# A change to a kernel

A Trainium2 kernel in raw Bass. Each change is traced through the code before it is run; then its result is given, and at the end why.

## The inputs

From the reference program:

~~~python
D_MODEL = 2048
BATCH = 1
SEQ = 256
DEPTH = 1
HEAD_DIM = 128
NSA_HEADS = 8
NSA_KV_HEADS = 2
CMP_LEN = 32
CMP_STRIDE = 16
CMP_HIDDEN = 2 * HEAD_DIM
SEL_BLOCK = 64
SEL_TOP_N = 16
NSA_WINDOW = 512
NSA_Q_CHUNK = 64
SWA_HEADS = 8
SWA_KV_HEADS = 2
SWA_WINDOW = 128
MOBA_HEADS = 8
MOBA_KV_HEADS = 2
MOBA_BLOCK = 256
MOBA_TOP_K = 3
MOBA_Q_CHUNK = 16
BAND_BLOCK = 128
N_BUCKETS = 32
BUCKET_MAX_DIST = 128
TOTAL_HEADS = NSA_HEADS + SWA_HEADS + MOBA_HEADS
N_BRANCHES = 3
MIX_WIDTH = NSA_HEADS * HEAD_DIM
D_FF = 4 * D_MODEL
RMS_EPS = 1e-6
NEG_INF = -1e30
FORCE_SCORE = 1e30
TINY = 1e-30
SPLIT_POINTS = tuple(int(v) for v in np.cumsum(SPLIT_SIZES)[:-1])
D_IN = sum(SPLIT_SIZES)
MEM_LEN = 256
EPS = 1e-6
POOL_WINDOWS = (2, 4, 8, 16)
POOL_GROUP_DIM = D_MODEL // 8
POOL_DIM = POOL_GROUP_DIM * len(POOL_WINDOWS)
HGRN_DK = 128
HGRN_DV = 128
HGRN_HEADS = D_MODEL // 256
HGRN_DIM = HGRN_HEADS * HGRN_DK
MIX_DIM = POOL_DIM + HGRN_DIM
IN_DIM = POOL_DIM + 4 * HGRN_DIM
def setup_inputs(seed=0):
    out = dict(first_inputs(seed))
    for name, value in second_inputs(seed + 1).items():
        if name != "x":
            out[name + "_2"] = value
    return out
def setup_inputs(seed=0):
    import zlib
    import numpy as np
    out = dict(_drawn_inputs(seed))
    spreads = {}
    factors = {'cmp_pos': 2.849,
     'swa_sinks': 8.0,
     'norm_mix': 7.232,
     'pool_scale_2': 3.863,
     'hgrn_norm_2': 8.0,
     'norm_xattn_2': 6.613,
     'norm_mem_2': 4.675,
     'norm_final_2': 7.973,
     'norm_mlp': 3.277,
     'norm_ffn_2': 8.0}
    for name, (base, spread) in spreads.items():
        noise = np.random.default_rng([zlib.crc32(name.encode()), seed]).standard_normal(out[name].shape)
        drawn = base * np.exp(spread * noise) if base else spread * noise
        out[name] = jnp.asarray(drawn.astype(out[name].dtype))
    for name, factor in factors.items():
        out[name] = (out[name] * factor).astype(out[name].dtype)
    return out
~~~

## The kernel

This version passes the check below. Parts that the changes do not touch are left out, as marked.

~~~python
from contextlib import ExitStack, contextmanager
import itertools
import math
import numpy as np
import concourse.bass as bass
from concourse import mybir
from concourse.alu_op_type import AluOpType as ALU
F32 = mybir.dt.float32
F32R = mybir.dt.float32r
U32 = mybir.dt.uint32
I32 = mybir.dt.int32
ACT = mybir.ActivationFunctionType
AX = mybir.AxisListType
ENG = mybir.EngineType
P = 128
D = 2048
S = 256
NH = S // P
DK = D // P
# ... lines 20 to 29 left out
N_EXP = 16
HALF = P // 2
# ... lines 32 to 36 left out
class Count:
    loop = None
    def __init__(self, ctx, nc, name, start=1):
        self.h, self.name, self.n, self.used = ctx.enter_context(nc.semaphore(name)), name, start, 0
        if start:
            nc.gpsimd.sem_inc(self.h, start)
    def now(self):
        if Count.loop and Count.loop[1].get(self.name):
            it, per = Count.loop
            return it * per[self.name] + (self.n + self.used)
        return self.n + self.used
    def inc(self, instruction, by=1):
        instruction.then_inc(self.h, by)
        if Count.loop:
            assert self.name in Count.loop[1], self.name
            self.used += by
        else:
            self.n += by
        return self.now()
class Slots:
    def __init__(self, low, high):
        self.parts = low, high
    def __getitem__(self, key):
        p, k, n = key
        if isinstance(k, slice):
            part = k.start // DK
# ... lines 63 to 65 left out
def build(nc, a, out):
    ctx = ExitStack()
    with ctx:
        def sb(name, shape, dt=F32):
            return ctx.enter_context(nc.sbuf_tensor(name, shape, dt))
# ... lines 71 to 75 left out
        pe, act, dve, pool, sp = nc.tensor, nc.scalar, nc.vector, nc.gpsimd, nc.sync
# ... lines 77 to 79 left out
        X = sb("X", [P, NH, D])
        Y = sb("Y", [P, NH * D])
        IDENT = sb("IDENT", [P, P])
# ... lines 83 to 86 left out
        SMALL = sb("SMALL", [P, 512])
# ... lines 88 to 96 left out
        PS = ctx.enter_context(nc.psum_tensor("PS", [P, 8, 512], F32))
# ... lines 98 to 111 left out
        lo_done = ctx.enter_context(nc.semaphore("lo_done"))
# ... lines 113 to 115 left out
        st = [count(f"st{i}") for i in range(2)]
        s_stage = count("s_stage")
        sw = [count(f"sw{i}", 0) for i in range(3)]
        s_act = count("s_act")
        s_dve = count("s_dve")
# ... lines 121 to 138 left out
        def A(i):
            return s_act.inc(i)
        def V(i):
            return s_dve.inc(i)
# ... lines 143 to 145 left out
        def stream_load(plan, beside):
            b = 0
            for passes, tiles in plan:
                def body(it, base, n=2 * len(tiles)):
                    for k, (w, index) in enumerate(tiles):
# ... lines 151 to 154 left out
                        if first - RAW_SLOTS in plain:
                            sp.wait_ge(pe_done, first - RAW_SLOTS + 2 + HL_SLOTS)
                        else:
                            sp.wait_ge(lo_done, it * n + (RAW_SLOTS + splits(first - RAW_SLOTS + 2)))
                        src = w[bass.ds(index(it), 1)].rearrange("t p n -> p (t n)")
                        sp.dma_start(RAW[:, slot:slot + 2, :].rearrange("p s n -> p (s n)"), src).then_inc(raw_in[slot // 2], 16)
# ... lines 161 to 168 left out
        def stream_experts(plan, ring):
            b = experts
            for passes, tiles in plan:
                n = 2 * len(tiles)
                assert n % WIDE_SLOTS == 0
                for it in range(passes):
                    for k, (w, index) in enumerate(tiles):
                        slot = (b - experts) % WIDE_SLOTS
                        if b - experts < RAW_SLOTS:
                            sp.wait_ge(lo_done, splits(b) + 2)
                        elif b - experts == RAW_SLOTS:
                            sp.wait_ge(pe_done, experts + HL_SLOTS)
                        elif b - experts == OWN_SLOTS:
                            sp.wait_ge(s_pe.h, state["routed"])
                        elif b - experts >= WIDE_SLOTS:
                            sp.wait_ge(lo_done, splits(b) + 2 + RAW_SLOTS - WIDE_SLOTS)
                        src = w[index(it)]
                        sp.dma_start(ring(slot, 2), src).then_inc(wide_in[slot // 2], 16)
# ... lines 187 to 198 left out
        def split(b, it=0, per=0):
# ... lines 200 to 205 left out
            act.activation(r["hi"][:, hl, :], r["raw"](k), ACT.Copy).then_inc(hi_done, 1)
            dve.wait_ge(hi_done, it * per + (splits(b) + 1))
            dve.tensor_tensor(r["lo"][:, hl, :], r["raw"](k), r["hi"][:, hl, :].bitcast(F32), ALU.subtract).then_inc(lo_done, 1)
        class Stage:
# ... lines 210 to 217 left out
            def gemm(self, blocks, kt0, pair, cols=W512, m=P, lhs=None, hooks={}, ready=None, part=None, x=(XH, XL)):
# ... lines 219 to 222 left out
                for j in range(blocks):
                    b = self.base + self.k
                    split(b + lead, self.it, self.per)
                    pe.wait_ge(lo_done, self.it * self.per + (splits(b) + 1 + RAW_SLOTS))
# ... lines 227 to 301 left out
        def scale(q, src, r):
# ... lines 303 to 306 left out
        def rstd(sums, out_, v, n, width):
            dve.tensor_scalar(v, sums, 1.0 / n, EPS, ALU.mult, ALU.add)
            dve.drain()
            rsqrt(out_, v, width)
        def rsqrt(out_, v, width):
# ... lines 312 to 314 left out
            dve.wait_ge(s_act.h, t)
# ... lines 316 to 324 left out
        R1ST, R2ND = SMALL[:, 468:470], SMALL[:, 470:472]
        def square_sums(src, ready=None):
            ss = SMALL[:, 464:466]
            t = V(dve.drain())
# ... lines 329 to 335 left out
            dve.wait_ge(s_act.h, t)
            rstd(ss, R1ST, SMALL[:, 466:468], D, 2)
            act.wait_ge(s_dve.h, V(dve.drain()))
        SUMS = SMALL[:, 448:464].rearrange("p (w h c) -> p w h c", w=2, h=2)
        def column_sums(c, squares=None, ready=None):
            cols = slice(c * 512, (c + 1) * 512)
            if ready is None:
                t = V(dve.drain())
            if c == 0:
                act.activation(SMALL[:, 500:501], IDENT[:, 0:1], ACT.Sqrt)
            if c == 0 and squares is None:
                act.wait_ge(s_lo.h, s_lo.now())
            if ready is None:
                act.wait_ge(s_dve.h, t)
            else:
                act.wait_ge(*ready)
            act.drain()
            for h in range(NH):
                o = PS[:, 6 + h, :] if squares is None else squares[:, h, :]
                ins = act.activation(o, X[:, h, cols], ACT.Square, accum_out=SUMS[:, 0, h, c:c + 1])
            A(ins)
        def factors_of_x(twice=False, for_act=True):
            n = 4 if twice else 2
            ss, v = SMALL[:, 464:464 + n], SMALL[:, 472:472 + n]
            dve.wait_ge(s_act.h, s_act.now())
            dve.tensor_reduce(ss, SMALL[:, 448:448 + 4 * n].rearrange("p (w c) -> p w c", c=4), AX.X, ALU.add)
            dve.drain()
            dve.tensor_scalar(v[:, 0:2], ss[:, 0:2], 1.0 / D, EPS, ALU.mult, ALU.add)
            dve.drain()
            if twice:
                dve.reciprocal(v[:, 2:4], v[:, 0:2])
                dve.drain()
                dve.tensor_tensor(v[:, 2:4], v[:, 2:4], ss[:, 2:4], ALU.mult)
                dve.drain()
                dve.tensor_scalar(v[:, 2:4], v[:, 2:4], 1.0 / D, EPS, ALU.mult, ALU.add)
                dve.drain()
            rsqrt(SMALL[:, 468:468 + n], v, n)
            if twice:
                dve.tensor_tensor(R2ND, R2ND, R1ST, ALU.mult)
            t = V(dve.drain())
            if for_act:
                act.wait_ge(s_dve.h, t)
        def pe_after_both():
            pe.wait_ge(s_dve.h, s_dve.now())
            pe.wait_ge(s_act.h, s_act.now())
        STAGE = work("stage", 0, 2048, 2)
        def store(pair, ready, slot, dst, func=ACT.Copy, r=None):
            act.wait_ge(pe_done, ready)
            act.wait_ge(st[slot].h, st[slot].now())
# ... lines 385 to 411 left out
        def fence():
            marks = [A(act.drain()), V(dve.drain()), T(pe.drain())]
# ... lines 414 to 420 left out
        dve.sem_inc(lo_done, RAW_SLOTS)
        pe.sem_inc(pe_done, HL_SLOTS)
        def input_rows(c):
            t = slice(c * 512, (c + 1) * 512)
            sp.dma_start(X[:, :, t], a["x"][0].rearrange("(h p) n -> p h n", p=P)[:, :, t]).then_inc(x_in[c], 16)
# ... lines 426 to 456 left out
        def gate_weights():
            act.wait_ge(sw[2].h, sw[2].now())
            t = A(act.activation(SWH[:, :], SW, ACT.Copy))
            dve.wait_ge(s_act.h, t)
# ... lines 461 to 482 left out
        def gate_unit(pair, hooks, base=0, it=None):
# ... lines 484 to 506 left out
        def compress_in(w):
# ... lines 508 to 528 left out
            xc_done[w] = V(dve.drain())
# ... lines 530 to 555 left out
        def compress_products(s, w, part):
            bank = 2 + 2 * w
# ... lines 558 to 569 left out
            if part:
                act.wait_ge(pe_done, s.base + s.k + HL_SLOTS)
# ... lines 572 to 586 left out
        def compress_out(w):
            pe.wait_ge(s_act.h, s_act.now())
# ... lines 589 to 611 left out
        def cmp_bias():
# ... lines 613 to 619 left out
            V(dve.drain())
# ... lines 621 to 623 left out
        def cmp_q(g):
            pe.wait_ge(ld[1].h, ld[1].now())
            pe.wait_ge(s_act.h, s_act.now())
# ... lines 627 to 634 left out
        def cmp_logits():
            pe.wait_ge(s_act.h, s_act.now())
# ... lines 637 to 651 left out
        def cmp_softmax():
            act.wait_ge(s_dve.h, s_dve.now())
            t = A(act.activation(CL, CL, ACT.Exp))
            dve.wait_ge(s_act.h, t)
# ... lines 656 to 712 left out
        def attend(n):
# ... lines 714 to 720 left out
            def transposes():
                if nsa:
                    pe.wait_ge(a_nsa.h, 128)
                    pe.wait_ge(s_act.h, state["ready"][0])
# ... lines 725 to 890 left out
        for it in range(2):
            s = Stage()
            for cc in range(2):
# ... lines 894 to 898 left out
                for m in range(3):
# ... lines 900 to 914 left out
                    merged[c] = s_dve.h, V(dve.drain())
# ... lines 916 to 949 left out
        def hidden_T(t):
            pe.wait_ge(s_act.h, t)
# ... lines 952 to 956 left out
        FG = work("fg", 8192, 2048)
# ... lines 958 to 976 left out
        squares = work("squares", 0, 2048).rearrange("p (w h n) -> p w h n", w=2, h=2)
# ... lines 978 to 1046 left out
        def pool_mean(c):
# ... lines 1048 to 1054 left out
            pe.wait_ge(s_act.h, s_act.now())
# ... lines 1056 to 1059 left out
        def pool_mix(c):
            pe.wait_ge(s_act.h, s_act.now())
# ... lines 1062 to 1067 left out
            dve.wait_ge(m_mixH.h, m_mixH.inc(act.activation(XH[:, 16 + c, :], PS[:, 6 + c % 2, 0:S], ACT.Copy, scale=PSC[:, c:c + 1])))
# ... lines 1069 to 1073 left out
        def first_load():
            act.wait_ge(s_pe.h, pool_read)
            for i in range(2):
                act.wait_ge(st[i].h, st[i].now())
# ... lines 1078 to 1100 left out
        V(dve.drain())
        levels = [32, 16, 8, 4, 2, 1, 0, 64, 128]
        q_gates = ld[1].now()
        for g in range(2):
# ... lines 1105 to 1124 left out
            def forget():
                dve.wait_ge(s_act.h, s_act.now())
# ... lines 1127 to 1134 left out
            def log_sum():
                act.wait_ge(s_dve.h, s_dve.now())
                dve.wait_ge(s_act.h, A(act.activation(EE[0], AA, ACT.Ln)))
# ... lines 1138 to 1143 left out
                V(dve.drain())
            def blocks_of(H, *v):
                return [x.rearrange("p (b n) -> p b n", n=2 * H) for x in v]
            def exponents(n):
# ... lines 1148 to 1160 left out
                act.wait_ge(s_dve.h, V(dve.tensor_tensor(ev_[:, :, 0:H], ref, av[:, :, 0:H], ALU.subtract)))
                A(act.activation(e, e, ACT.Exp))
            exp_done = {}
            def factors(n):
# ... lines 1165 to 1168 left out
                dve.wait_ge(s_act.h, exp_done[n])
                dve.tensor_tensor(ev_[:, :, H:2 * H], ev_[:, :, H:2 * H], qv[:, :, H:2 * H], ALU.mult)
                exp_done[n, "f"] = V(dve.tensor_tensor(ev_[:, :, 0:H], ev_[:, :, 0:H], kv[:, :, 0:H], ALU.mult))
            def products(n):
                H = levels[n]
                lft, rgt = (EE[n % 2], EE[n % 2]) if H else (KK, QQ)
                if H:
                    pe.wait_ge(s_dve.h, exp_done[n, "f"])
                b = 4 if n % 2 == 0 else 6
                if n >= 2:
                    pe.wait_ge(s_dve.h, exp_done[n - 2, "m"])
                if H == 128:
                    for i in range(4):
                        mm = pe.matmul(PS[:, b, i * P:(i + 1) * P], lft[:, i * S:i * S + P], rgt[:, i * S + P:(i + 1) * S],
                                       start=True, stop=True)
                else:
                    for i in range(4):
                        for h in range(NH):
                            c = slice(i * S + h * P, i * S + h * P + P)
                            mm = pe.matmul(PS[:, b + h, i * P:(i + 1) * P], lft[:, c], rgt[:, c], start=True, stop=True)
                exp_done[n, "p"] = T(mm)
            def masked(n):
# ... lines 1191 to 1193 left out
                if H == 128:
                    exp_done[n, "m"] = V(dve.tensor_copy(SC[:, :, P:2 * P], PS[:, b, :].rearrange("p (i n) -> p i n", i=4)))
                    return
                mk = MASK[:, {64: 0, 32: 1, 16: 2, 8: 3, 4: 4, 2: 5, 1: 6, 0: 7}[H], :].bitcast(U32).unsqueeze(1).to_broadcast([P, 4, P])
                dve.memset(SMALL[:, 500:501], 0.0)
# ... lines 1199 to 1201 left out
                exp_done[n, "m"] = V(ins)
            def out_products():
                pe.wait_ge(s_dve.h, s_dve.now())
                pe.wait_ge(ld[1].h, ld[1].now())
                for i in range(4):
                    c = slice(i * P, (i + 1) * P)
# ... lines 1208 to 1212 left out
            def out_squares():
                act.wait_ge(s_pe.h, s_pe.now())
                A(act.activation(EE[1], PS[:, 4:6, :].rearrange("p a n -> p (a n)"), ACT.Square))
                act.wait_ge(ld[2].h, ld[2].now())
                A(act.activation(EE[0], qff, ACT.Sigmoid))
            def out_norm():
                dve.wait_ge(s_act.h, s_act.now())
                dve.wait_ge(ld[2].h, ld[2].now())
                dve.tensor_reduce(HS, EE[1].rearrange("p (i n) -> p i n", i=8), AX.X, ALU.add)
                dve.tensor_tensor(EE[0], EE[0], qff, ALU.mult)
                dve.drain()
                rstd(HS, HR, HV, P, 8)
            def out_gate():
                e8 = EE[0].rearrange("p (i n) -> p i n", i=8)
                dve.tensor_tensor(e8, e8, HR.unsqueeze(2).to_broadcast([P, 8, P]), ALU.mult)
                dve.drain()
                dve.tensor_tensor(e8, e8, HG.unsqueeze(1).to_broadcast([P, 8, P]), ALU.mult)
                dve.drain()
                dve.tensor_tensor(HO[:, :, :], PS[:, 4:6, :], EE[0].rearrange("p (h n) -> p h n", h=2), ALU.mult)
                V(dve.drain())
# ... lines 1233 to 1236 left out
            def exps_of(n):
                exponents(n)
                exp_done[n] = s_act.now()
            steps = {0: [transposes, loads], 1: [forget], 2: [log_sum], 4: [lambda: exps_of(0)]}
            for n in range(len(levels)):
# ... lines 1242 to 1246 left out
                steps[k + 1] = [lambda n=n: products(n)]
# ... lines 1248 to 1255 left out
            for u in range(4):
                hooks = {k - 8 * u: (lambda v=v: [f() for f in v]) for k, v in steps.items() if 8 * u <= k < 8 * u + 8}
                store(u % 2, s.gemm(8, 0, u % 2, hooks=hooks), u % 2, cols_of(XKV, g * D + u * 512))
# ... lines 1259 to 1263 left out
        MK, MV = ([work(f"{n}{b}", at_, 1024, 2) for b, at_ in enumerate(o)] for n, o in (("mk", (3072, 0)), ("mv", (4096, 1024))))
# ... lines 1265 to 1269 left out
        M1, M2, M3 = SMALL[:, 0:2], SMALL[:, 2:4], SMALL[:, 4:6]
        XD = float(W512) ** -0.5
        heads = D // W512
# ... lines 1273 to 1283 left out
        def kv_load(u):
# ... lines 1285 to 1287 left out
            for dst, c in ((MK[u % 2], 0), (MV[u % 2], D)):
# ... lines 1289 to 1292 left out
        def cross(u):
            def query(pair, ready):
                act.wait_ge(pe_done, ready)
                act.wait_ge(m_kqT.h, u)
                for h in range(NH):
                    ins = act.activation(MQ[:, h, :], PS[:, 2 * pair + h, :], ACT.Copy, scale=R1ST[:, h:h + 1])
                state["query"] = ev[pair].h, ev[pair].inc(ins)
            def transposes():
# ... lines 1301 to 1304 left out
                for src, bank in ((MK[u % 2], 6), (MQ, 4)):
                    for i in range(4):
                        for h in range(NH):
                            mm = pe.transpose(PS[:, bank + i // 2, (i % 2) * S + h * P:(i % 2) * S + h * P + P],
                                              src[:, h, i * P:(i + 1) * P], IDENT[:, :])
# ... lines 1310 to 1312 left out
                m_qT.inc(act.activation(MQT.rearrange("p i n -> p (i n)"), PS[:, 4:6, :].rearrange("p a n -> p (a n)"), ACT.Copy))
                dve.wait_ge(m_kqT.h, u + 1)
                m_kT.inc(dve.tensor_copy(MKT.rearrange("p i n -> p (i n)"), PS[:, 6:8, :].rearrange("p a n -> p (a n)")))
            def scores():
# ... lines 1317 to 1323 left out
                dve.tensor_reduce(M1, PS[:, 6, :].rearrange("p (h n) -> p h n", h=NH), AX.X, ALU.max)
# ... lines 1325 to 1329 left out
                for h in range(NH):
                    act.activation(MP[:, h, :], PS[:, 6, h * S:(h + 1) * S], ACT.Exp, scale=XD, bias=M1[:, h:h + 1], accum_out=M2[:, h:h + 1])
                m_exp.inc(act.drain())
            def probs_T():
                pe.wait_ge(m_exp.h, u + 1)
                for k in range(2):
                    for h in range(NH):
                        mm = pe.transpose(PS[:, 7, k * S + h * P:k * S + h * P + P], MP[:, h, k * P:(k + 1) * P], IDENT[:, :])
                act.wait_ge(m_pT.h, m_pT.inc(mm))
                act.wait_ge(m_value.h, u)
                m_pTc.inc(act.activation(MPT.rearrange("p k n -> p (k n)"), PS[:, 7, :], ACT.Copy))
# ... lines 1341 to 1360 left out
        def add_head(u, hooks={}, after=None):
            s = Stage()
            pe.wait_ge(s_lo.h, state["hidden", u])
            for c in range(4):
                hk = {k - 2 * c: f for k, f in hooks.items() if 2 * c <= k < 2 * c + 2}
                add_to_x(c % 2, s.gemm(2, 16 + 4 * u, c % 2, hooks=hk), slice(c * 512, (c + 1) * 512))
                if after:
                    after(c)
            s.end()
        TRI, ONES, IOTA = (Y[:, c:c + P] for c in (2304, 2432, 2560))
        SQUARES = Y[:, 0:1024].rearrange("p (h n) -> p h n", h=2)
        RANK = SMALL[:, 40:44]
        RESET = Y[:, 2688:2720]
# ... lines 1374 to 1385 left out
        def router_weights():
            dve.wait_ge(sw[2].h, sw[2].now())
            w = SW[:, 0:DK * 20].rearrange("p (k n) -> p k n", n=20)
            t = V(dve.tensor_tensor(w, w, GAIN[:, 5, :].unsqueeze(2).to_broadcast([P, DK, 20]), ALU.mult))
            act.wait_ge(s_dve.h, t)
            t = A(act.activation(SWH[:, 0:DK * 20], SW[:, 0:DK * 20], ACT.Copy))
            dve.wait_ge(s_act.h, t)
            dve.wait_ge(ld[0].h, ld[0].now())
            dve.tensor_scalar(RESET.rearrange("p (g n) -> p g n", n=4), RANK.unsqueeze(1).to_broadcast([P, 8, 4]), 3.5, None, ALU.is_lt)
            m_router.inc(dve.tensor_tensor(SWL[:, 0:DK * 20], SW[:, 0:DK * 20], SWH[:, 0:DK * 20].bitcast(F32), ALU.subtract))
        def rows_T_of_x(c):
            pe.wait_ge(*x_final[c])
            x_T[c] = transpose_split(X, 4 * c + 4, 16, banks=(4, 5), j0=4 * c)
# ... lines 1399 to 1410 left out
        def token_hi(c):
            t = slice(c * 512, (c + 1) * 512)
            act.wait_ge(*x_final[c])
            m_thi.inc(act.activation(HTOK[0][:, :, t], X[:, :, t], ACT.Copy))
        def token_lo(c):
            t = slice(c * 512, (c + 1) * 512)
            dve.wait_ge(m_thi.h, c + 1)
            m_tlo.inc(dve.tensor_tensor(HTOK[1][:, :, t], X[:, :, t], HTOK[0][:, :, t].bitcast(F32), ALU.subtract))
        def routed_T(c):
# ... lines 1420 to 1422 left out
            column_sums(c, squares=SQUARES)
# ... lines 1424 to 1449 left out
        def keep_on(n):
            for _ in range(n):
                pe.matmul(PS[:, 0, 0:P], IDENT[:, :], IDENT[:, :], start=True, stop=True)
        rows_T_of_x(3)
        column_sums(3, squares=SQUARES, ready=x_final[3])
        factors_of_x(for_act=False)
        keep_on(6)
        mm = router_part(3)
        state["routed"] = T(mm)
        act.wait_ge(s_pe.h, state["routed"])
        LOGT = SMALL[0:20, 192:448]
        logits_out = A(act.activation(LOGT, PS[0:20, 7, 0:S], ACT.Copy))
        keep_on(3)
        pe.wait_ge(s_act.h, logits_out)
        for h in range(NH):
            mm = pe.transpose(PS[:, 7, h * 20:(h + 1) * 20], LOGT[:, h * P:(h + 1) * P], IDENT[0:20, 0:20])
# ... lines 1466 to 1469 left out
        for x in (s_act, s_dve, s_pe):
# ... lines 1471 to 1478 left out
        FG = sb("FINAL", [P, 2048])[:, :]
        stream_experts(plan[-2:], ring_at)
        COMB = GATE[:, :, 0:16]
        GROUPS, E4, OHG, CG = (SMALL[:, c:c + 8].rearrange("p (h n) -> p h n", h=2) for c in (0, 64, 56, 24))
        BEST1, BEST2 = SMALL[:, 8:16], SMALL[:, 16:24]
        T1, T2, PG, WB, TG, R1 = (SMALL[:, 72 + 2 * i:74 + 2 * i] for i in range(6))
        SEL, SEL2, O1, O2, COUNT, OG1, OG2, CHOSEN = (SMALL[:, c:c + 32] for c in (192, 224, 256, 292, 324, 356, 388, 128))
        SLOT = SMALL[:, 160:192].rearrange("p (h n) -> p h n", h=2)
# ... lines 1487 to 1494 left out
        def wide(v, n):
            return v.unsqueeze(2).to_broadcast([P, v.shape[1], n])
        groups = OHG.rearrange("p h n -> p (h n)")
        group_counts = CG.rearrange("p h n -> p (h n)")
        dve.tensor_tensor(by_half(SEL), logits[:, :, 4:20], wide(R1ST, 16), ALU.mult)
        dve.tensor_tensor(GROUPS, logits[:, :, 0:4], wide(R1ST, 4), ALU.mult)
        dve.drain()
        dve.tensor_reduce(BEST1, by_group(SEL), AX.X, ALU.max)
        dve.tensor_reduce(TG, GROUPS, AX.X, ALU.max)
# ... lines 1504 to 1507 left out
        dve.tensor_tensor_scan(COUNT, RESET, O1, 0.0, ALU.mult, ALU.add)
        dve.tensor_tensor_scan(group_counts, RESET[:, 0:8], groups, 0.0, ALU.mult, ALU.add)
# ... lines 1510 to 1513 left out
        dve.scalar_tensor_tensor(out=SEL2, in0=O1, scalar=-3e38, in1=SEL, op0=ALU.mult, op1=ALU.add)
        dve.tensor_tensor(by_group(OG1), by_group(O1), wide(groups, 4), ALU.mult)
        dve.drain()
        dve.tensor_reduce(BEST2, by_group(SEL2), AX.X, ALU.max)
# ... lines 1518 to 1520 left out
        dve.tensor_tensor_scan(COUNT, RESET, O2, 0.0, ALU.mult, ALU.add)
# ... lines 1522 to 1525 left out
        chosen = V(dve.tensor_tensor(CHOSEN, OG1, OG2, ALU.add))
        RB, RR = Y[:, 1792:2048], Y[:, 2048:2304].rearrange("p (h n) -> p h n", h=2)
        for h in range(NH):
            ins = dve.tensor_scalar(RR[:, h, :], ONES, R1ST[:, h:h + 1], None, ALU.mult)
        factors_spread = V(ins)
        def weights():
# ... lines 1532 to 1535 left out
            dve.tensor_reduce(T1, by_half(BEST1), AX.X, ALU.add)
            dve.tensor_reduce(T2, by_half(BEST2), AX.X, ALU.add)
            dve.drain()
            dve.tensor_tensor(E4, GROUPS, wide(TG, 4), ALU.subtract)
            t = V(dve.tensor_tensor(WB, T2, T1, ALU.subtract))
            act.wait_ge(s_dve.h, t)
            A(act.activation(E4, E4, ACT.Exp))
            t = A(act.activation(WB, WB, ACT.Exp))
            dve.wait_ge(s_act.h, t)
            dve.tensor_reduce(PG, E4, AX.X, ALU.add)
            dve.tensor_scalar(T1, WB, 1.0, None, ALU.add)
# ... lines 1547 to 1555 left out
            dve.tensor_tensor(OG1, OG1, OG2, ALU.add)
            dve.drain()
            dve.tensor_tensor(COMB, by_half(OG1), wide(PG, 16), ALU.mult)
            V(dve.drain())
# ... lines 1560 to 1570 left out
        ROUNDED = pair_memory.enter_context(nc.sbuf_tensor("ROUNDED", [P, 3072], F32R))
        GT = ROUNDED[:, 0:512].rearrange("p (x n) -> p x n", x=2)
        G2 = ROUNDED[:, 512:1024].rearrange("p (h n) -> p h n", h=2)
        YH, YL = (ROUNDED[:, c:c + 1024].rearrange("p (b n) -> p b n", b=2) for c in (1024, 2048))
        SIG, HID, HIDT = (Y[:, c:c + 512] for c in (0, 512, 1024))
        G1 = Y[:, 1536:1792].rearrange("p (h n) -> p h n", h=2)
        CW = SMALL[:, 288:290]
# ... lines 1578 to 1589 left out
        m_yh = Count(ctx, nc, "m_yh", 0)
        m_yl = Count(ctx, nc, "m_yl", 0)
        m_out = Count(ctx, nc, "m_out", 0)
        m_add = Count(ctx, nc, "m_add", 0)
        def pick(g):
            if g:
                dve.wait_ge(m_gath.h, m_gath.now())
            for h in range(NH):
                ins = dve.tensor_tensor(G2[:, h, :].rearrange("p (x n) -> p x n", x=4), IOTA[:, 0:HALF].unsqueeze(1).to_broadcast([P, 4, HALF]),
                                        SLOT[:, h, 4 * g:4 * g + 4].unsqueeze(2).to_broadcast([P, 4, HALF]), ALU.is_equal)
            m_pick.inc(ins)
        def gather_products(g, u):
            bank = 6 if u % 2 else (0 if g else 4)
# ... lines 1603 to 1613 left out
            for k in range(4):
                kt = 4 * u + k
                for part in range(2):
                    for h in range(NH):
                        mm = pe.matmul(PS[:, bank + k // 2, (k % 2) * 256:(k % 2) * 256 + 256],
                                       HTOK[part][:, h, kt * P:(kt + 1) * P], G2[:, h, :],
                                       start=part + h == 0, stop=part + h == 2)
                if k % 2:
                    marks.append(m_gath.inc(mm))
            return bank, marks
# ... lines 1624 to 1631 left out
        def norms_out(g):
# ... lines 1633 to 1635 left out
            m_rsC.inc(act.activation(RB, PS[:, 6, 0:256], ACT.Copy))
            dve.wait_ge(m_rsC.h, g + 1)
        def slots_out(g, u, bank, marks):
            for k in range(4):
                if k % 2 == 0:
                    dve.wait_ge(m_gath.h, marks[k // 2])
                ins = dve.scalar_tensor_tensor(out=XS[:, 4 * u + k, :], in0=PS[:, bank + k // 2, (k % 2) * 256:(k % 2) * 256 + 256],
# ... lines 1643 to 1651 left out
        dve.tensor_reduce(R1[:, 0:1], PS[:, 1, 0:16], AX.X, ALU.max)
        dve.drain()
        dve.tensor_scalar(FULL[:, :], R1[:, 0:1], HALF + 0.5, None, ALU.is_gt)
        full_known = V(dve.drain())
# ... lines 1656 to 1661 left out
        for e in (pool, sp):
            e.wait_ge(s_dve.h, full_known)
        ld[3].inc(act.dma_start(FG, a["norm_final_2"].partition_broadcast(P)), 16)
        full = nc.values_load(FULL[0:1, 0:1], min_val=0, max_val=1)
        at_branch = {c.name: c.n for c in counts}, dict(at), list(bank_free)
        def rows(p):
            if p:
                dve.wait_ge(m_rowsT.h, m_rowsT.now())
            for x in range(2):
                for h in range(NH):
                    ins = dve.tensor_scalar(G1[:, h, x * HALF:(x + 1) * HALF], IOTA[:, 0:HALF],
                                            SLOT[:, h, 2 * p + x:2 * p + x + 1], None, ALU.is_equal)
            m_rows.inc(ins)
        def rows_T(p):
# ... lines 1676 to 1681 left out
            for h in range(NH):
                pe.transpose(PS[:, 7, h * P:(h + 1) * P], G1[:, h, :], IDENT[:, :])
# ... lines 1684 to 1686 left out
            if p >= 2:
                act.wait_ge(m_out.h, m_out.now() - 4)
                act.wait_ge(m_yl.h, m_yl.now() - 4)
            act.activation(GT[:, p % 2, :], PS[:, 7, 0:256], ACT.Copy)
            act.activation(CW[0:HALF, p % 2:p % 2 + 1], PS[0:HALF, 7, 256:257], ACT.Copy)
            m_rowsC.inc(act.activation(CW[HALF:P, p % 2:p % 2 + 1], PS[HALF:P, 7, 257:258], ACT.Copy))
        combined = [0]
        def tile_pair(b, x):
            k = b + 2 * x - experts
            slot = k % WIDE_SLOTS
            pe.wait_ge(wide_in[slot // 2], 16 * (k // WIDE_SLOTS + 1))
            return ring_at(slot, 2).rearrange("p (k n) -> p k n", k=4)
        def two_products(b, bank, lhs, first, last):
            w = [tile_pair(b, 0), tile_pair(b, 1)]
            for q in range(4):
                for x in range(2):
                    mm = pe.matmul(PS[x * HALF:(x + 1) * HALF, bank, :], lhs(q, x), w[x][:, q, :],
                                   start=first and q == 0, stop=last and q == 3)
                    if q == 3:
                        mm.then_inc(lo_done, 2)
        def used(b):
            return splits(b) + RAW_SLOTS
        def expert_pair(p):
            g, base = p // 2, experts + 48 * p
            def slots(t):
                return lambda q, x: XS[:, 4 * t + q, (2 * (p % 2) + x) * HALF:(2 * (p % 2) + x + 1) * HALF]
# ... lines 1713 to 1717 left out
            for m in range(2):
                for t in range(4):
# ... lines 1720 to 1726 left out
                    two_products(base + 16 * m + 4 * t, m, slots(t), t == 0, t == 3)
                    if p and m == 0 and t == 0:
                        scatter(4 * p - 1)
# ... lines 1730 to 1734 left out
                if m == 0:
                    act.wait_ge(lo_done, used(base + 16))
                    if p:
                        act.wait_ge(m_hid.h, m_hid.now())
                    m_sig.inc(act.activation(SIG, PS[:, 0, :], ACT.Sigmoid))
            dve.wait_ge(m_sig.h, m_sig.now())
            dve.tensor_tensor(SIG, SIG, PS[:, 0, :], ALU.mult)
            dve.drain()
            dve.wait_ge(lo_done, used(base + 32))
            if p:
                dve.wait_ge(m_hidT.h, m_hidT.now())
            m_hid.inc(dve.tensor_tensor(HID, SIG, PS[:, 1, :], ALU.mult))
            pe.wait_ge(m_hid.h, m_hid.now())
            pe.wait_ge(m_slots.h, m_slots.now())
            for k in range(4):
                mm = pe.transpose(PS[:, 6, k * P:(k + 1) * P], HID[:, k * P:(k + 1) * P], IDENT[:, :])
            act.wait_ge(m_hidT.h, m_hidT.inc(mm))
            m_hidC.inc(act.activation(HIDT, PS[:, 6, :], ACT.Copy))
# ... lines 1753 to 1758 stand in the diff
                act.wait_ge(lo_done, used(base + 36 + 4 * c))
                if n >= 2:
                    act.wait_ge(m_out.h, n - 1)
                yh, ps, cw = YH[:, c % 2, :], PS[:, 2 + c % 2, :], CW[:, p % 2:p % 2 + 1]
                dve.wait_ge(m_yh.h, m_yh.inc(act.activation(yh, ps, ACT.Copy, scale=cw)))
                m_yl.inc(dve.scalar_tensor_tensor(out=YL[:, c % 2, :], in0=ps, scalar=cw, in1=yh.bitcast(F32),
                                                  op0=ALU.mult, op1=ALU.subtract))
                if p % 2 and g < 3:
# ... lines 1767 to 1818 stand in the diff
            SG = Y[:, 1024:2048]
            HIDDEN = tuple(dense_memory.enter_context(nc.sbuf_tensor(n, [P, 8, S], F32R)) for n in ("HIDDEN_H", "HIDDEN_L"))
            HI2, LO2 = (dense_memory.enter_context(nc.sbuf_tensor(n, [P, 2, BLK], F32R)) for n in ("HI2", "LO2"))
            def expert_hidden(e, gate, up):
                act.wait_ge(pe_done, gate[1])
                act.wait_ge(s_dve.h, s_dve.now())
                t = A(act.activation(SG, pair_ap(gate[0]).rearrange("p h n -> p (h n)"), ACT.Sigmoid))
                dve.wait_ge(s_act.h, t)
                sg3 = SG.rearrange("p (h n) -> p h n", h=2)
                ev[gate[0]].inc(dve.tensor_tensor(sg3, sg3, pair_ap(gate[0]), ALU.mult))
                dve.drain()
                dve.wait_ge(pe_done, up[1])
                dve.wait_ge(s_tp.h, s_tp.now())
                for h in range(NH):
                    ins = dve.scalar_tensor_tensor(out=HB[:, h, :], in0=pair_ap(up[0])[:, h, :], scalar=COMB[:, h, bass.ds(e, 1)],
                                                   in1=sg3[:, h, :], op0=ALU.mult, op1=ALU.mult)
                ev[up[0]].inc(ins)
                return V(dve.drain())
# ... lines 1837 to 1841 left out
            def dense_pair(s, it):
                state["down"] = s.it * s.per + (s.base + HL_SLOTS)
                r = {}
                for m in range(2):
                    for t in range(4):
                        for x in range(2):
                            r[m, x] = 2 * m + x, s.gemm(2, 0, 2 * m + x, part=(4 * t, DK))
# ... lines 1849 to 1851 left out
                for c in range(4):
                    add_to_x(c % 2, s.gemm(4, 0, c % 2, x=HIDDEN), slice(c * 512, (c + 1) * 512))
            with nc.Else():
# ... lines 1855 to 1860 left out
                for b in range(1):
                    split(experts + b)
                lead, hooks, ready = first_unit(GAIN[:, 5, :], 0, scaled=(X, R1ST))
# ... lines 1864 to 1866 left out
                pe.wait_ge(s_lo.h, ready[7])
                weights()
                with loop(N_EXP // 2 - 1, {"ev0": 3, "ev1": 3, "ev2": 1, "ev3": 1, "s_act": 2, "s_dve": 2, "s_tp": 4, "s_hi": 4, "s_lo": 4}) as it:
                    s = Stage(it)
                    dense_pair(s, it)
                s.end()
                s = Stage()
                dense_pair(s, N_EXP // 2 - 1)
                s.end()
                fence()
                for c in range(4):
                    column_sums(c)
                fence()
                factors_of_x()
                dve.wait_ge(ld[3].h, ld[3].now())
                for q in range(4):
                    c = slice(q * 512, (q + 1) * 512)
                    for h in range(NH):
# ... lines 1885 to 1891 stand in the diff
def make_plan(a):
    plan = []
    def unit(w, group, per=0, tall=D // W512, at=0):
        return [(a[w], lambda it, j=j: it * (per * tall) + (at + group * tall + j)) for j in range(tall)]
    def rows(w, r0, tall, per=1):
        return [(a[w], lambda it, c=c: it * per + (c * tall + r0)) for c in range(4)]
    plan.append((1, unit("w_in", 0)))
    plan.append((2, unit("w_in", 1, 2) + unit("w_in", 2, 2)))
    plan.append((3, unit("w_in", 5, 2) + unit("w_in", 6, 2)))
    merge = [(1, unit("w_in", 11 + u)) for u in range(12)]
    plan.append(merge[0])
    beside = [(a["cmp_w1"], lambda it, n=n: n) for n in range(8)]
    plan.append((1, sum((beside[2 * n:2 * n + 2] + merge[1][1][n:n + 1] for n in range(4)), [])))
    plan += merge[2:]
    for group in (0, 2):
        plan.append((1, sum((unit("w_branch", group + u, 0, 2, 8 * m) for u in range(2) for m in range(3)), [])))
    def square(w):
        plan.append((1, unit(w, 0) + unit(w, 1)))
# ... lines 1910 to 1924 left out
    for passes, first in ((N_EXP // 2 - 1, 0), (1, N_EXP // 2 - 1)):
# ... lines 1926 to 1956 left out
def tiled(w, rows=W512, cols=W512):
    w = np.asarray(w)
    w = w.reshape(-1, w.shape[-2] // rows, rows // P, P, w.shape[-1] // cols, cols)
    return w.transpose(0, 4, 1, 3, 2, 5).reshape(-1, P, rows // P * cols)
# ... lines 1961 to 1965 left out
def kernel(**inputs):
# ... lines 1967 to 1980 left out
    out = nc.dram_tensor("out", (1, S, D), F32, kind="ExternalOutput").ap()
# ... lines 1982 to 1984 left out
~~~

## The check

Each version is built for the chip and then run in the instruction-level simulator with its race detector on. The run must end, and the outputs must be finite and agree with the reference within bounds. A version can fail by a data race, a semaphore race, a deadlock, NaN or inf, wrong values, a read of memory that it has not written, or a refusal by the build. The simulator fills memory that was never written with NaN and refuses most reads of bytes that still belong to an earlier tile.

## Change 1, to the kernel above

~~~diff
--- before.py
+++ after.py
@@ -1753,6 +1753,8 @@
             pe.wait_ge(m_hidC.h, m_hidC.now())
             for c in range(4):
                 n = 4 * p + c
+                if n == 2 * N_EXP - 1:
+                    break
                 if n >= 2:
                     pe.wait_ge(m_yl.h, n - 1)
                 two_products(base + 32 + 4 * c, 2 + c % 2, lambda q, x: HIDT[:, q * P + x * HALF:q * P + (x + 1) * HALF], True, True)
@@ -1767,52 +1769,108 @@
                     gather(g + 1, c)
                 if c:
                     scatter(n - 1, last_columns if p == N_EXP // 2 - 1 else None)
+            if p == N_EXP // 2 - 1:
+                last_chunk(p, base + 44)
+        LAST_SUMS = SMALL[:, 292:302].rearrange("p (h c) -> p h c", h=2)
+        m_half = Count(ctx, nc, "m_half", 0)
+        m_sq = Count(ctx, nc, "m_sq", 0)
+        squared = [0, 0]
+        def squares(h, cols, k, added):
+            act.wait_ge(m_add.h, added)
+            act.wait_ge(m_sq.h, squared[h])
+            squared[h] = m_sq.inc(act.activation(Y[:, h * 512:h * 512 + cols.stop - cols.start], X[:, h, cols], ACT.Square,
+                                    accum_out=LAST_SUMS[:, h, k:k + 1]))
         def last_columns(c):
-            column_sums(c)
+            t = slice(c * 512, (c + 1) * 512)
             if c == 0:
+                act.activation(SMALL[:, 500:501], IDENT[:, 0:1], ACT.Sqrt)
+            for h in range(NH):
+                squares(h, t, c, m_add.now())
+            if c == 1:
                 dve.wait_ge(ld[3].h, ld[3].now())
-            else:
-                t = slice((c - 1) * 512, c * 512)
-                dve.wait_ge(s_act.h, squared[c - 1])
-                dve.tensor_tensor(X[:, :, t], X[:, :, t], FG[:, t].unsqueeze(1).to_broadcast([P, 2, 512]), ALU.mult)
-            squared[c] = s_act.now()
-        squared = {}
-        def scatter(n, after=None):
+                dve.wait_ge(m_sq.h, 2)
+                dve.tensor_tensor(X[:, :, 0:512], X[:, :, 0:512], FG[:, 0:512].unsqueeze(1).to_broadcast([P, 2, 512]), ALU.mult)
+        def last_chunk(p, b):
+            n = 4 * p + 3
+            w = [tile_pair(b, 0), tile_pair(b, 1)]
+            yh, yl, cw = YH[:, 1, :], YL[:, 1, :], CW[:, p % 2:p % 2 + 1]
+            def products(a):
+                pe.wait_ge(m_yl.h, n - 1 + a)
+                for q in range(4):
+                    for x in range(2):
+                        mm = pe.matmul(PS[x * HALF:(x + 1) * HALF, 3 - a, 0:256], HIDT[:, q * P + x * HALF:q * P + (x + 1) * HALF],
+                                       w[x][:, q, a * 256:(a + 1) * 256], start=q == 0, stop=q == 3)
+                        if a and q == 3:
+                            mm.then_inc(lo_done, 2)
+                if a == 0:
+                    act.wait_ge(m_half.h, m_half.inc(mm))
+                    act.wait_ge(m_out.h, n - 1)
+                else:
+                    act.wait_ge(lo_done, used(b + 4))
+                t = slice(a * 256, (a + 1) * 256)
+                dve.wait_ge(m_yh.h, m_yh.inc(act.activation(yh[:, t], PS[:, 3 - a, 0:256], ACT.Copy, scale=cw)))
+                return m_yl.inc(dve.scalar_tensor_tensor(out=yl[:, t], in0=PS[:, 3 - a, 0:256], scalar=cw, in1=yh[:, t].bitcast(F32),
+                                                         op0=ALU.mult, op1=ALU.subtract))
+            def scatter_half(a, split):
+                t = slice(a * 256, (a + 1) * 256)
+                o = 4 + 2 * a
+                pe.wait_ge(m_yl.h, split)
+                if a == 0:
+                    pe.wait_ge(m_add.h, n - 1)
+                for h in range(NH):
+                    for part, y in enumerate((yh, yl)):
+                        mm = pe.matmul(PS[:, o + h, 0:256], GT[:, p % 2, h * P:(h + 1) * P], y[:, t], start=part == 0, stop=part == 1)
+                dve.wait_ge(m_out.h, m_out.inc(mm))
+                x = X[:, :, 1536 + a * 256:1792 + a * 256]
+                return m_add.inc(dve.tensor_tensor(x, PS[:, o:o + 2, 0:256], x, ALU.add))
+            split0 = products(0)
+            scatter(n - 1, bank=0)
+            added = m_add.now()
+            squares(0, slice(1024, 1536), 2, added)
+            split1 = products(1)
+            squares(1, slice(1024, 1536), 2, added)
+            added = scatter_half(0, split0)
+            for h in range(NH):
+                squares(h, slice(1536, 1792), 3, added)
+            added = scatter_half(1, split1)
+            squares(0, slice(1792, 2048), 4, added)
+            dve.drain()
+            dve.tensor_tensor_reduce(Y[:, 1024:1280], X[:, 1, 1792:2048], X[:, 1, 1792:2048], 1.0, 0.0, ALU.mult, ALU.add,
+                                     LAST_SUMS[:, 1, 4:5])
+        def scatter(n, after=None, bank=4):
             p, c = n // 4, n % 4
             pe.wait_ge(m_yl.h, n + 1)
             pe.wait_ge(m_rowsC.h, p + 1)
             if n == 0:
                 pe.wait_ge(m_slots.h, 4)
-            if n:
+            if n and bank == 4:
                 pe.wait_ge(m_add.h, n)
             for h in range(NH):
                 for part, y in enumerate((YH, YL)):
-                    mm = pe.matmul(PS[:, 4 + h, :], GT[:, p % 2, h * P:(h + 1) * P], y[:, c % 2, :], start=part == 0, stop=part == 1)
+                    mm = pe.matmul(PS[:, bank + h, :], GT[:, p % 2, h * P:(h + 1) * P], y[:, c % 2, :], start=part == 0, stop=part == 1)
             dve.wait_ge(m_out.h, m_out.inc(mm))
             x = X[:, :, c * 512:(c + 1) * 512]
-            m_add.inc(dve.tensor_tensor(x, PS[:, 4:6, :], x, ALU.add))
+            m_add.inc(dve.tensor_tensor(x, PS[:, bank:bank + 2, :], x, ALU.add))
             if after:
                 after(c)
         with nc.If(full == 0):
             for p in range(N_EXP // 2):
                 expert_pair(p)
-            scatter(2 * N_EXP - 1, last_columns)
-            factors_of_x()
-            for c in (0, 3, 1, 2):
+            ss, v = SMALL[:, 464:466], SMALL[:, 472:474]
+            dve.drain()
+            dve.wait_ge(m_sq.h, m_sq.now())
+            dve.tensor_reduce(ss, LAST_SUMS, AX.X, ALU.add)
+            dve.drain()
+            rstd(ss, R1ST, v, D, 2)
+            act.wait_ge(s_dve.h, V(dve.drain()))
+            for c, h in ((0, 0), (1, 0), (0, 1), (1, 1), (2, 0), (2, 1), (3, 0), (3, 1)):
                 t = slice(c * 512, (c + 1) * 512)
-                for h in range(NH):
-                    o, r = X[:, h, t], R1ST[:, h:h + 1]
-                    if c < 2:
-                        ins = act.activation(o, o, ACT.Copy, scale=r)
-                    elif c == 2:
-                        ins = dve.tensor_scalar(o, o, r, None, ALU.mult)
-                    else:
-                        ins = dve.scalar_tensor_tensor(out=o, in0=o, scalar=r, in1=FG[:, t], op0=ALU.mult, op1=ALU.mult)
-                if c < 2:
-                    sp.wait_ge(s_act.h, A(ins))
+                o, r = X[:, h, t], R1ST[:, h:h + 1]
+                if c == 0:
+                    sp.wait_ge(s_act.h, A(act.activation(o, o, ACT.Copy, scale=r)))
                 else:
-                    sp.wait_ge(s_dve.h, V(ins))
-                st[0].inc(sp.dma_start(out[0, :, t].rearrange("(h p) n -> p h n", p=P), X[:, :, t]), 16)
+                    sp.wait_ge(s_dve.h, V(dve.scalar_tensor_tensor(out=o, in0=o, scalar=r, in1=FG[:, t], op0=ALU.mult, op1=ALU.mult)))
+                st[0].inc(sp.dma_start(out[0, h * P:(h + 1) * P, t], o), 16)
         pair_memory.close()
         with ExitStack() as dense_memory:
             HB = Y[:, 0:1024].rearrange("p (h n) -> p h n", h=2)
@@ -1885,7 +1943,8 @@
                         ins = dve.scalar_tensor_tensor(out=X[:, h, c], in0=X[:, h, c], scalar=R1ST[:, h:h + 1], in1=FG[:, c],
                                                        op0=ALU.mult, op1=ALU.mult)
                     act.wait_ge(s_dve.h, V(ins))
-                    st[0].inc(act.dma_start(out[0, :, c].rearrange("(h p) n -> p h n", p=P), X[:, :, c]), 16)
+                    for h in range(NH):
+                        st[0].inc(act.dma_start(out[0, h * P:(h + 1) * P, c], X[:, h, c]), 16)
             assert at["b"] == total and at["stage"] == len(plan)
         act.wait_ge(st[0].h, st[0].now())
         act.wait_ge(st[1].h, st[1].now())
~~~

### Trace

1. The diff, in order.
 - `expert_pair`: the c loop breaks at n = 31, and `last_chunk(p, base + 44)` is called for p = 7.
 - New `LAST_SUMS` (SMALL 292:302), semaphores `m_half` and `m_sq` (both from 0), and `squares`, which writes Y[0:512] or Y[512:1024].
 - `last_columns`: `column_sums` replaced by `squares`; FG multiplication only for columns 0:512.
 - `last_chunk`: half-width products in banks 3 and 2, scatter of chunk 30 in banks 0 and 1, half scatters in banks 4, 5 and 6, 7, and a `tensor_tensor_reduce` into Y[1024:1280].
 - `scatter`: a `bank` argument.
 - If branch: own reduction and `rstd`, eight stores instead of four.
 - Else branch: eight stores.

2. Break and chunk coverage. For p = 7, c runs 0..3 with n = 28..31. c = 1 calls scatter(28, last_columns) and c = 2 calls scatter(29, last_columns). n = 31 breaks, so scatter(30) is missing from the loop; `scatter(n - 1, bank=0)` in `last_chunk` issues it. scatter(27) stays in `if p and m == 0 and t == 0`. The skipped gather is guarded by `g < 3`, and g = 3. The tile base base+32+12 equals base+44. All chunks are covered once.

3. Weights and `lo_done`. Does the ring get its increments? `if a and q == 3: mm.then_inc(lo_done, 2)` gives 2 for each x, 4 in all, as in `two_products`. The increments come only at a = 1, after both halves have read w. ACT waits for `used(b + 4)` = used(base+48), the value the old c = 3 trip used. For a = 0, `m_half` rides on the last matmul; the Trainium skill's TensorE page states that matmuls complete in program order, so x = 0 is finished too.

4. Banks 3 and 2. Chunk n raises `m_yl` to n+1. Products(0) waits for 30: chunk 29, the last user of bank 3, has been read by DVE, and DVE had waited for ACT's read through `m_yh`. Products(1) waits for 31: chunk 30 in bank 2 is read. M = 64 at partitions 0 and 64, so the two x groups own different quadrants and their starts do not clear each other.

5. YH[:, 1] and YL[:, 1]. Chunk 29 used them; scatter(29) raises `m_out` to 30, and ACT waits for n-1 = 30 before writing. DVE follows through `m_yh`. `m_yl` becomes 32 (split0) and 33 (split1); `scatter_half` waits for exactly these values. Closed.

6. Scatter of chunk 30 in banks 0 and 1 skips `pe.wait_ge(m_add.h, n)`. Can gate or up data still be read there? ACT's sigmoid is followed by `m_sig`; DVE reads bank 0, then bank 1, and increments `m_hid`; PE waits for `m_hid` before the transposes of the same pair. Free. GT and `m_rowsC` ≥ 8 are waited for.

7. Half scatters. Banks 4, 5: `pe.wait_ge(m_add.h, n - 1)` = 30, the add of scatter(29). Banks 6, 7 have no such wait. Bank 6 last held the HID transposes, copied by ACT under `m_hidC`, which PE waited for. Bank 7 last held rows_T(7), read by ACT under `m_rowsC` ≥ 8, also waited for. No later user of bank 7 is printed; parts of lines 1720 to 1734 are left out, but the old `column_sums` wrote banks 6 and 7 at this point too. X columns 1536:1792 and 1792:2048 are added once each.

8. `squares` over Y[0:1024], that is SIG and HID. First call is after scatter(28). DVE's last read of SIG precedes `m_hid`; PE's read of HID ends at `m_hidT`, which ACT waited for before HIDT. So both are dead on ACT's queue. The output reuse is guarded: `squared[0]` runs 0, 1, 3, 5, 7 and ends at 9; `squared[1]` runs 0, 2, 4, 6 and ends at 8. The nine increments all come from ACT, a strict FIFO, so no wait can be met by a different source.

9. X reads. After scatter(28) `m_add` = 29, after 29 it is 30, after 30 it is 31, after the halves 32 and 33. Each `squares` waits for its value. The FG multiply of 0:512 waits for `m_sq` ≥ 2, both first squares, each behind `m_add` 29, so neither read nor earlier add can overlap it.

10. Deadlock check. ACT: yh of chunk 30, squares needing `m_add` 30, products(0), squares needing `m_add` 31, products(1). DVE: yl 30, add 29, FG multiply needing `m_sq` 2, yl half, add 30. PE: products(0), scatter(30), products(1), halves. Add 30 needs only scatter(30), which needs `m_yl` 31; ACT's products(1) copy then needs PE's products(1), which waits only for `m_yl` 31. Every edge points back in issue order, so there is no cycle.

11. `tensor_tensor_reduce` writes Y[1024:1280], which is HIDT. PE's last HIDT read is products(1), before scatter_half(1); DVE waited for `m_out` 33, and matmuls finish in order. `dve.drain()` separates it from the add that wrote X[:, 1, 1792:2048]. Both inputs are the same SBUF address, so their quadrants match, and the scalars look like scale 1.0 and seed 0.0. The printed code shows no other use of this call, so its argument order rests on the builder; that remains open.

12. LAST_SUMS. h = 0 gets k = 0..4 from ACT; h = 1 gets k = 0..3 from ACT and k = 4 from DVE. All ten are written. CW ends at 290; O2 (292:324) is router scratch whose printed users lie before the branch or in the Else side; the lines 1578 to 1589 are left out. The reduction waits for `m_sq` 9 and a drain, so it sees all ten. ss, v and R1ST take the addresses of `factors_of_x`, and drains precede each dependent read.

13. Final scaling. Columns 0 already carry FG and get only R1ST on ACT, which waits for DVE's drain after `rstd`. Columns 1 to 3 get R1ST and FG on DVE, after `m_sq` 9 released ACT's reads. Each store waits for its own A or V. The row slice h*P matches "(h p)".

14. `st[0]`. If branch: 8 × 16. Else: 4 q × 2 h = 8 × 16. The shared final wait finds the same total on both sides.

15. Names. `squares` rebinds the earlier work array of that name, but it is defined after the router phase; `column_sums` has its own parameter. `last_chunk` and `last_columns` exist before the If runs. Two more semaphores are added; the total cannot be formed.

16. Weighing. No access without an order and no unmet wait was found. The riskiest new accesses are the half scatter into banks 6 and 7, closed by `pe.wait_ge(m_rowsC.h, p + 1)` and the `m_hidC` wait, and the reuse of HIDT, closed by `dve.wait_ge(m_out.h, m_out.inc(mm))`. The residual risk is a build refusal over the new reduce call. The forecast is a pass.

Verdict before the run: it passes the check (chance of passing: 77 in 100).

### Result

The version passed the check. It also gave the right result on a Trainium2 chip.

## Why change 1 passed

A near version failed with a semaphore race:

~~~text
SemaphoreRace: Activation (I-18755) waits for semaphore $129 st0 >= 481, which can be met by SP (I-16148) (incremented it to 433), SP (I-16151) (incremented it to 449), SP (I-16154) (incremented it to 465), SP (I-16157) (incremented it to 481) and also by SP (I-16160) (incremented it to 497), SP (I-16163) (incremented it to 513), SP (I-16166) (incremented it to 529), SP (I-16169) (incremented it to 545): on hardware the wait may pass after either.
~~~

From that version to this one:

~~~diff
--- before.py
+++ after.py
@@ -1944,5 +1944,6 @@
                                                        op0=ALU.mult, op1=ALU.mult)
                     act.wait_ge(s_dve.h, V(ins))
-                    st[0].inc(act.dma_start(out[0, :, c].rearrange("(h p) n -> p h n", p=P), X[:, :, c]), 16)
+                    for h in range(NH):
+                        st[0].inc(act.dma_start(out[0, h * P:(h + 1) * P, c], X[:, h, c]), 16)
             assert at["b"] == total and at["stage"] == len(plan)
         act.wait_ge(st[0].h, st[0].now())
~~~

The easiest place to break is the shared ending, `act.wait_ge(st[0].h, st[0].now())`. `Count.inc` adds to the count while the kernel is built, in both branches, though only one runs. The If branch now issues eight stores, each `st[0].inc(sp.dma_start(out[0, h * P:(h + 1) * P, t], o), 16)`, so it adds 128. The wait can name one value for both branches only if the Else branch also adds 128.

The line that secures this is in the Else branch: `for h in range(NH):` around `act.dma_start(out[0, h * P:(h + 1) * P, c], X[:, h, c])`, four q times two h times 16, which is 128.

The near version kept one Else store per q, 64 in all. Its message shows eight SP increments, to 433, 449, 465, 481, 497, 513, 529 and 545, so the If branch starts at 417. ACT waited for 481 = 417 + 64, the Else total. Four of the eight stores could meet it, and so could all eight, so the kernel could end with four stores still in flight. How the builder sets the two branches to one count is in left-out lines; the message fixes the value as 481. With eight stores on both sides the wait is 545, which only the complete set reaches.

The trace in hindsight. The forecast was right. Step 14 decided it: "8 × 16" on both sides, 128 each, is the fact the near version lacked, though the step did not say what a mismatch would do, and step 16 ranked other accesses as riskiest. Step 11's "PE's last HIDT read is products(1), before scatter_half(1)" stands: recounted, `m_out` reaches 33 after scatter_half(1), and matmuls complete in order. Step 8's counts recount correctly: nine increments, `squared[0]` ending at 9. The result settles step 11's doubt about the call's arguments, as the values agreed, and step 15's doubt about semaphore space. Step 7 rested partly on left-out lines, step 12 on lines left out around CW and SMALL.

To carry over. When a change alters the number of DMA stores in one branch of a runtime If, check that the other branch adds the same total to the semaphore that a wait after both branches uses.
